# A change to a kernel

A Trainium2 kernel in raw Bass. Each change is traced through the code before it is run; then its result is given, and at the end why.

## The inputs

From the reference program:

~~~python
D_MODEL = 1024
BATCH = 1
SEQ = 256
DEPTH = 2
HEAD_DIM = 64
ROPE_THETA = 500000.0
ROT_DIM = HEAD_DIM // 4
GRID_W = 64
EPS = 1e-6
NEG_INF = -1e30
QBLK = 128
A_HEADS = 3 * D_MODEL // (4 * HEAD_DIM)
A_WIDTH = A_HEADS * HEAD_DIM
A_PATTERNS = ((128, 1), (512, 4), (2048, 16))
B_GROUP_DIM = 64
B_GROUPS = D_MODEL // (4 * B_GROUP_DIM)
B_WIDTH = B_GROUPS * B_GROUP_DIM
B_CHUNK = 128
EVEN_IN = 3 * A_WIDTH + 2 * B_WIDTH
C_HEADS = D_MODEL // (2 * HEAD_DIM)
C_Q_RANK = D_MODEL // 4
C_KV_RANK = D_MODEL // 8
C_NOPE = HEAD_DIM
C_ROPE = HEAD_DIM // 2
C_V = HEAD_DIM
D_HEADS = D_MODEL // (2 * HEAD_DIM)
D_KV_HEADS = 2
D_GROUP = D_HEADS // D_KV_HEADS
D_THETA = 10000.0
ODD_IN = C_Q_RANK + C_KV_RANK + C_ROPE + (D_HEADS + 2 * D_KV_HEADS) * HEAD_DIM
N_EXPERTS = 16
EC_FACTOR = 2
EXPERT_FF = 512
N_Q_HEADS = 8
N_KV_HEADS = 2
GROUP = N_Q_HEADS // N_KV_HEADS
WINDOW = 128
ATTN_BLOCK = WINDOW
Q_WIDTH = N_Q_HEADS * HEAD_DIM
KV_WIDTH = N_KV_HEADS * HEAD_DIM
def setup_inputs(seed=0):
    out = dict(first_inputs(seed))
    for name, value in second_inputs(seed + 1).items():
        if name != "x":
            out[name + "_2"] = value
    return out
def setup_inputs(seed=0):
    import zlib
    import numpy as np
    out = dict(_drawn_inputs(seed))
    spreads = {}
    factors = {'even_gmlp_norm': 2.966,
     'even_b_spatial': 2.881,
     'odd_cq_norm': 8.0,
     'odd_ckv_norm': 8.0,
     'odd_dq_norm': 8.0,
     'odd_dk_norm': 8.0,
     'norm_ffn1_2': 4.677,
     'norm_mix_2': 3.495,
     'norm_ffn2_2': 5.541,
     'attn_sinks_2': 18.126,
     'conv_ln_g_2': 22.343,
     'conv_ln_b_2': 23.126,
     'gate_a_b_2': 51.319,
     'gate_x_b_2': 33.801,
     'norm_final_2': 22.141,
     'conv_b_b_2': 8.0,
     'lru_conv_b_2': 4.944,
     'rel_bias_2': 3.226}
    for name, (base, spread) in spreads.items():
        noise = np.random.default_rng([zlib.crc32(name.encode()), seed]).standard_normal(out[name].shape)
        drawn = base * np.exp(spread * noise) if base else spread * noise
        out[name] = jnp.asarray(drawn.astype(out[name].dtype))
    for name, factor in factors.items():
        out[name] = (out[name] * factor).astype(out[name].dtype)
    return out
~~~

## The kernel

This version passes the check below. Parts that the changes do not touch are left out, as marked.

~~~python
from contextlib import ExitStack
import concourse.bass as bass
import numpy as np
from concourse import mybir
F32 = mybir.dt.float32
F32R = mybir.dt.float32r
ACT = mybir.ActivationFunctionType
ALU = mybir.AluOpType
AX = mybir.AxisListType
P = 128
T = 256
NT = T // P
D = 1024
KD = D // P
SLOT = 4096
RING = 6
EPS, LN_EPS = 1e-6, 1e-5
# ... lines 18 to 25 left out
HD = 64
A_HEADS, C_HEADS, G_HEADS, S_HEADS = 12, 8, 8, 8
C_DIM = 96
# ... lines 29 to 33 left out
START, N_SLOTS = {}, 0
# ... lines 35 to 42 left out
def columns(parts):
    at, out = 0, {}
# ... lines 45 to 50 left out
SPAN = 512
def build(nc, stream, params, consts, buckets, final_rows, x_in, out):
    ctx = ExitStack()
    with ctx:
        def sb(name, shape, dt=F32):
            return ctx.enter_context(nc.sbuf_tensor(name, shape, dt))
        def sem(name):
            return ctx.enter_context(nc.semaphore(name))
# ... lines 59 to 69 left out
        work = sb("work", [P, 14848])
        stat = sb("stat", [P, 256])
        ones = sb("ones", [E, T])
        bank = [ctx.enter_context(nc.psum_tensor(f"bank{i}", [P, 512], F32)) for i in range(8)]
        spread = nc.dram_tensor("spread", [8, SPAN], F32)
        def pc(name):
            return par[:, PCOL[name][0]:PCOL[name][1]]
# ... lines 77 to 80 left out
        W = work
        def region(at, shape):
            n = int(np.prod(shape))
            ap = W[:, at:at + n]
            if len(shape) == 2:
                return ap.rearrange("p (a b) -> p a b", a=shape[0])
            if len(shape) == 3:
                return ap.rearrange("p (a b c) -> p a b c", a=shape[0], b=shape[1])
            return ap
# ... lines 90 to 92 left out
        norm_lo, cat_lo = part("norm_lo", cat_base, 0, [KD, T]), part("cat_lo", xn_base, 0, [KD, T])
        act_hi, act_lo = part("act_hi", work_base, 3072, [2, T]), part("act_lo", work_base, 3584, [2, T])
# ... lines 95 to 101 stand in the diff
        x_loaded = sem("x_loaded")
        slot_in = [sem(f"slot_in{i}") for i in range(RING)]
# ... lines 104 to 108 left out
        power_in = sem("power_in")
        power_out = sem("power_out")
# ... lines 111 to 113 left out
        turn_src = sem("turn_src")
        proj_done = [sem("proj0_done"), sem("proj1_done")]
        proj_free = [sem("proj0_free"), sem("proj1_free")]
        dve_step = sem("dve_step")
        gelu_done = sem("gelu_done")
        gating_in = sem("gating_in")
# ... lines 120 to 125 stand in the diff
        heads_done = sem("heads_done")
        norm_done = sem("norm_done")
# ... lines 128 to 169 left out
        def ge(eng, s, v):
            if v > 0:
                eng.wait_ge(s, v)
        def slot(n):
            return ring[:, n % RING, :]
        def loaded(eng, n):
            eng.wait_ge(slot_in[n % RING], 16 * (n // RING + 1))
        def used(eng, n):
            eng.wait_ge(slot_used[n % RING], n // RING + 1)
# ... lines 179 to 181 left out
        def step(eng, ins):
            ins.then_inc(dve_step, 1)
            dve_steps[0] += 1
            eng.wait_ge(dve_step, dve_steps[0])
        def norm_groups(q):
            groups = []
            for b in range(4):
                pieces = [(xn[:, t, (2 * b + kk) * P:(2 * b + kk + 1) * P], kk * T + t * P, P, P)
                          for kk in range(2) for t in range(NT)]
                outs = [(hT[:, 2 * b + kk, :], (P, kk * T, T), gains[:, q, 2 * b + kk:2 * b + kk + 1])
                        for kk in range(2)]
                groups.append((pieces, outs))
            return groups
# ... lines 195 to 215 left out
        late = region(13824, (4, T))
        qkA = [late[:, b, :] if b < 4 else
               uA[:, b // 2 % 2, A_QK + 512 * (b // 8) + b % 2 * T:A_QK + 512 * (b // 8) + (b % 2 + 1) * T] for b in range(12)]
# ... lines 219 to 232 stand in the diff
             [(cT[:, k, :], (P, k * T, T), cg[:, k:k + 1]) for k in range(2)]),
            ([(uC[:, t, 256:384], t * P, P, P) for t in range(NT)], [(cT[:, 2, :], (P, 0, T), cg[:, 2:3])]),
        ]
        C2_GROUPS = pair_groups(
# ... lines 237 to 244 stand in the diff
        gluf = W[:, 1536:1536 + 4 * (T + KW - 1)]
        gate_s = region(2680, (2, T))
        qkS = region(3192, (6, T))
        bias_s = region(4728, (S_HEADS, 2 * T))
        rows_s = region(TMP - 1024, (S_HEADS, 2 * T))
        conv_s = [cat[:, c // 2, 512 + (c % 2) * T:512 + (c % 2 + 1) * T] for c in range(4)]
        onehot = W[0:32, 8824:8824 + SPAN]
# ... lines 252 to 258 stand in the diff
        pad_rf = W[:, 2048:2048 + KD * (T + LW - 1)]
        rec = region(4120, (KD, T))
        dec = region(6168, (KD, T))
# ... lines 262 to 279 left out
        top8 = W[0:E, 11296:11304]
        posT = region(11304, (NT, E))
        silu_f = region(2048, (2, T))
# ... lines 283 to 289 stand in the diff
            TURN_AT[name] = (len(TURNS), len(TURNS) + len(groups))
            TURNS += groups
        SPLIT_TURNS = ("n0", "cat_a", "n2", "n4", "cat_s", "n6", "n7", "n9")
        TURN_DONE, totals = [], {}
        for name, (first, end) in TURN_AT.items():
# ... lines 295 to 298 left out
        def turn_pe(pe, name, lo=0, hi=None):
            first, end = TURN_AT[name]
            for g in range(first + lo, end if hi is None else first + hi):
                if g >= 4:
                    pe.wait_ge(*TURN_DONE[g - 4])
                for src, at, rows, cols in TURNS[g][0]:
                    last = nc.tensor.transpose(bank[g % 4][0:rows, at:at + cols], src, ident)
                last.then_inc(turned, 1)
        def turn_evac(eng, which, name):
            for g in range(*TURN_AT[name]):
                if g % 2 != which:
                    continue
                eng.wait_ge(turned, g + 1)
                for dst, (rows, at, n), gain in TURNS[g][1]:
                    src = bank[g % 4][0:rows, at:at + n]
                    if which == 0:
                        last = nc.scalar.activation(dst, src, ACT.Copy, scale=1.0 if gain is None else gain)
                    elif gain is None:
                        last = nc.vector.tensor_copy(dst, src)
                    else:
                        last = nc.vector.tensor_scalar(dst, src, gain, None, ALU.mult)
                last.then_inc(turn_out[which], 1)
        CAT_FROM = {"cat_a": 3, "cat_s": 2}
        def split_evac(eng, which, name, j):
            g = TURN_AT[name][0] + j - CAT_FROM.get(name, 0)
            if which == 0:
                eng.wait_ge(turned, g + 1)
            else:
                eng.wait_ge(turn_hi, TURN_DONE[g][1])
            low = cat_lo if name.startswith("cat") else norm_lo
            for kk in range(2):
                k = 2 * j + kk
                src, high = bank[g % 4][:, kk * T:(kk + 1) * T], hT_hi[:, k, :]
                gain = None if name.startswith("cat") else gains[:, int(name[1:]), k:k + 1]
# ... lines 333 to 339 left out
            last.then_inc(turn_lo if which else turn_hi, 1)
        def turns_out(eng, name):
            first, end = TURN_AT[name]
            for g in range(max(first, end - 2), end):
                eng.wait_ge(*TURN_DONE[g])
# ... lines 345 to 370 left out
        def split_high(act, name, u, it=0):
# ... lines 372 to 376 left out
            nc.scalar.activation(high_buf(name, u), raw_unit(name, u), ACT.Copy).then_inc(hi_done, 1)
# ... lines 378 to 391 left out
        PROJ, PROJ_AT = [], {}
        SPLIT_PROJ = {"a_in": "n0", "a_out": "cat_a", "c_in": "n2", "c_out": "cat_c", "s_out": "cat_s", "r_out": None}
        TURNED_FROM = {"cat_a": 3, "cat_c": 4, "cat_s": 2}
        def left_ready(pe, name, j):
# ... lines 396 to 400 left out
            else:
                pe.wait_ge(*TURN_DONE[TURN_AT[turns][0] + j - TURNED_FROM.get(turns, 0)])
        def plain(n, width, last=True):
            w = slot(n).rearrange("p (k n) -> p k n", k=KD)
            return (n, KD, lambda k: w[:, k, 0:width], lambda k, t: hT[:, k, t * P:(t + 1) * P], width, last)
# ... lines 406 to 408 left out
        def stage(name, items):
            PROJ_AT[name] = (len(PROJ), len(PROJ) + len(items))
            PROJ.extend(items)
        n = START["a_in"]
# ... lines 413 to 419 stand in the diff
        stage("c_out", [plain(START["c_out"] + c, 512) for c in range(2)])
        n = START["s_in"]
        stage("s_in", [plain(n + 2, 512), plain(n + 3, 256)])
        stage("s_out", [plain(START["s_out"] + c, 512) for c in range(2)])
        stage("r_out", [plain(START["r_out"] + c, 512) for c in range(2)])
        LAST_ADDS = {PROJ_AT[s][1] - 1 for s in ("a_out", "c_out", "s_out", "r_out")}
        def split_stage(m):
            for name in SPLIT_PROJ:
                first, end = PROJ_AT[name]
# ... lines 429 to 446 stand in the diff
                                              start=(k == 0), stop=(k == tiles - 1))
                    if t == 1 and last_use:
                        release(mm, n)
                    else:
                        mm.then_inc(proj_done[t], 1)
        def split_proj_pe(pe, name, after=None):
            first, end = PROJ_AT[name]
            left_lo = norm_lo if name in ("a_in", "c_in") else cat_lo
            for m in range(first, end):
# ... lines 456 to 479 left out
                for j in range(4):
# ... lines 481 to 493 left out
                    for kk in range(2):
                        for t in range(NT):
                            mm = nc.tensor.matmul(proj_bank(m, t)[:, 0:width], hT_hi[:, 2 * j + kk, t * P:(t + 1) * P],
# ... lines 497 to 505 stand in the diff
                if j == 2 and midway is not None:
                    midway()
                if name != "a_out" and j >= TURNED_FROM.get(SPLIT_PROJ[name], 0):
                    split_evac(eng, which, SPLIT_PROJ[name], j)
                if j >= EARLY or name not in STAGE_AFTER.values():
                    part_of(eng, name, j)
            for m in range(first, end):
# ... lines 513 to 519 stand in the diff
        def proj_out(eng, m, t):
            if split_stage(m):
                name, c = split_stage(m)
                eng.wait_ge(unit_used, UNIT_BASE[name] + 4 * c + 4)
            elif t == 1 and PROJ[m][5]:
                used(eng, PROJ[m][0])
# ... lines 526 to 535 stand in the diff
        def proj_copy(eng, name, t, dst):
            first, end = PROJ_AT[name]
            for m in range(first, end):
                proj_copy_one(eng, m, t, dst(m - first))
        def projected(eng, name):
            m = PROJ_AT[name][1] - 1
            eng.wait_ge(proj_free[0], freed(m, 0))
            eng.wait_ge(proj_free[1], freed(m, 1))
        def residual_add(v, name):
            first, end = PROJ_AT[name]
            for m in range(first, end):
                for t in range(NT):
                    early = m == end - 1 and t == 0 and name in TAILS
                    if early:
                        v.wait_ge(tail_done, TAILS.index(name) + 1)
# ... lines 551 to 553 left out
                    add = nc.vector.tensor_tensor(xs, proj_bank(m, t)[:, :], xs, ALU.add)
                    if early:
                        add.then_inc(x_half, 1)
                    else:
                        add.then_inc(x_ready if m == end - 1 and t == 1 else proj_free[t], 1)
        X_SOURCE = [(x_loaded, 16), (x_ready, 1), (scatter_added, 4), (x_ready, 2), (scatter_added, 8), (x_ready, 3),
                    (x_ready, 4), (x_ready, 5), (x_ready, 6), (x_ready, 7), (x_ready, 8), (x_ready, 9)]
# ... lines 561 to 567 stand in the diff
        def norm_act(act, p, name=None):
            act.wait_ge(*((x_half, X_HALF[p]) if p in X_HALF else X_SOURCE[p]))
            squares = W[:, D:2 * D]
            nc.scalar.activation(squares, x[:, 0, :], ACT.Square, accum_out=stat[:, SS:SS + 1]).then_inc(sq_done, 1)
# ... lines 572 to 575 left out
            if name is not None:
                act.wait_ge(power_out, POWERS[name] + 1)
                nc.scalar.activation(xn[:, 0, :], x[:, 0, :], ACT.Copy, scale=stat[:, RS:RS + 1]).then_inc(xn_done[0], 1)
        def power_pool(pool, name, src, dst, w):
            pool.wait_ge(power_in, POWERS[name] + 1)
            nc.gpsimd.tensor_tensor(stat[:, dst:dst + w], stat[:, src:src + w], cc("half")[:, 0:w],
                                    ALU.pow).then_inc(power_out, 1)
        def norm_root(v, p, name):
            v.wait_ge(*X_SOURCE[p])
            nc.vector.tensor_tensor_reduce(xn[:, 1, :], x[:, 1, :], x[:, 1, :], 1.0, 0.0, ALU.mult, ALU.add,
                                           stat[:, SS + 1:SS + 2]).then_inc(sq_done, 1)
            v.wait_ge(sq_done, 2 * (p + 1))
            nc.vector.tensor_scalar(stat[:, MS:MS + 2], stat[:, SS:SS + 2], 1.0 / D, EPS, ALU.mult,
                                    ALU.add).then_inc(power_in, 1)
            v.wait_ge(power_out, POWERS[name] + 1)
        def norm_dve(v, p, q):
            norm_root(v, p, f"n{q}")
            nc.vector.tensor_scalar(xn[:, 1, :], x[:, 1, :], stat[:, RS + 1:RS + 2], None, ALU.mult).then_inc(xn_done[1], 1)
# ... lines 594 to 613 left out
        def half_rows(h):
            return slice(64 * (h % 2), 64 * (h % 2) + 64)
        band = cc("band")
        HEADS = {
# ... lines 618 to 626 stand in the diff
                   lambda s, h=h: uS[:, s, 640 + (h // 4) * HD:640 + (h // 4 + 1) * HD],
                   HD ** -0.5, lambda t, h=h: bias_s[:, h, t * T:(t + 1) * T]) for h in range(S_HEADS)],
        }
        PAIRS = {name: len(heads) // 2 for name, heads in HEADS.items()}
        PAIR_AT = {"a": 0, "c": PAIRS["a"], "s": PAIRS["a"] + PAIRS["c"]}
        SINK_NEG = 216
        def pair_stat(g, what):
            at = 20 * (g % 3) + 4 * ("top", "sums", "sink", "sink_exp", "rsum").index(what)
# ... lines 635 to 637 left out
        def scores_pe(pe, name, i):
            g, heads = PAIR_AT[name] + i, HEADS[name][2 * i:2 * i + 2]
# ... lines 640 to 655 left out
        def weigh_pe(pe, name, i):
            g, heads = PAIR_AT[name] + i, HEADS[name][2 * i:2 * i + 2]
            ge(pe, cat_low, g - 1)
            for s in range(NT):
                for hh in range(2):
                    if s == 0:
                        pe.wait_ge(probsT_done, 2 * g + hh + 1)
                    at = hh * NT * T + s * T
# ... lines 664 to 667 left out
        def attend_pe(pe, name, between=None):
            n = PAIRS[name]
            scores_pe(pe, name, 0)
            scores_pe(pe, name, 1)
            if between is not None:
                between()
            for i in range(n):
                if i + 2 < n:
                    scores_pe(pe, name, i + 2)
                turn_probs_pe(pe, name, i)
                if i >= 1:
                    weigh_pe(pe, name, i - 1)
            weigh_pe(pe, name, n - 1)
        def exp_act(act, name, i):
            g, heads = PAIR_AT[name] + i, HEADS[name][2 * i:2 * i + 2]
            act.wait_ge(masked_done, g + 1)
            top, sums = pair_stat(g, "top"), pair_stat(g, "sums")
            for hh, head in enumerate(heads):
                for t in range(NT):
                    row, c = PROBS[name][:, g % 3, hh, t * T:(t + 1) * T], 2 * hh + t
                    masked = head[4] is not None
                    src = row if masked else score_bank(g, hh)[:, t * T:(t + 1) * T]
# ... lines 690 to 694 left out
        def probsT_act(act, name, i):
            g = PAIR_AT[name] + i
            ge(act, heads_done, g - 1)
            for hh in range(2):
                act.wait_ge(probs_turned, 2 * g + hh + 1)
                nc.scalar.activation(PROBS_T[name][:, g % 2, hh * 512:(hh + 1) * 512], bank[hh][:, :],
                                     ACT.Copy).then_inc(probsT_done, 1)
        def heads_hi_act(act, name, i):
            g = PAIR_AT[name] + i
            act.wait_ge(heads_done, g + 1)
            nc.scalar.activation(hT_hi[:, i, :], bank[2 + g % 2][:, 0:T], ACT.Copy).then_inc(cat_hi, 1)
        def attend_act(act, name, between=None):
            n = PAIRS[name]
            for i in range(n):
                exp_act(act, name, i)
                if i == 0 and between is not None:
                    between()
                if i >= 1:
                    probsT_act(act, name, i - 1)
                if i >= 2:
                    heads_hi_act(act, name, i - 2)
            probsT_act(act, name, n - 1)
            heads_hi_act(act, name, n - 2)
            heads_hi_act(act, name, n - 1)
        def masked_dve(v, name, i):
            g, heads = PAIR_AT[name] + i, HEADS[name][2 * i:2 * i + 2]
# ... lines 721 to 759 left out
        def attend_dve(v, name, between=None, first=None):
            n = PAIRS[name]
            masked_dve(v, name, 0)
            masked_dve(v, name, 1)
            if first is not None:
                first()
            for i in range(n):
                norm_probs_dve(v, name, i)
                if i + 2 < n:
                    masked_dve(v, name, i + 2)
                if i >= 2:
                    heads_lo_dve(v, name, i - 2)
                if between is not None:
                    between(i)
            heads_lo_dve(v, name, n - 2)
            heads_lo_dve(v, name, n - 1)
        def rope(v, items, half, signal=None, at=TMP, scratch=W):
            temps = []
            for view, cos, sin in items:
# ... lines 779 to 783 left out
                for lo in range(0, r, 2 * half):
                    mid, hi = lo + half, lo + 2 * half
# ... lines 786 to 802 left out
        def a_mix_dve(v):
            def gate_norm():
                v.wait_ge(gelu_done, 1)
                v.wait_ge(params_in, 16)
                sq = xnf[:, 1536:2048].rearrange("p (t c) -> p t c", t=NT)
# ... lines 808 to 810 left out
                nc.vector.tensor_scalar(stat[:, 80:88], stat[:, 80:88], 1.0 / HD, EPS, ALU.mult,
                                        ALU.add).then_inc(power_in, 1)
            def gate_scale():
                v.wait_ge(power_out, POWERS["gmlp"] + 1)
# ... lines 815 to 819 left out
                nc.vector.tensor_tensor(gate_v, gate_v, pc("gmlp").unsqueeze(1).to_broadcast([P, NT, 256]),
                                        ALU.mult).then_inc(gating_in, 1)
            def rotate():
                v.wait_ge(proj_free[0], freed(A_IN + 3, 0))
                v.wait_ge(proj_free[1], freed(A_IN + 3, 1))
# ... lines 825 to 827 left out
            def gate_product():
# ... lines 829 to 833 left out
                last.then_inc(turn_src, 1)
            def after(c):
                if c == 1:
                    gate_norm()
                elif c == 2:
                    gate_scale()
                elif c == 3:
                    rotate()
                    gate_product()
                elif c == 4:
                    turn_evac(v, 1, "a")
# ... lines 845 to 848 left out
        def a_mix_act(act):
            def after(c):
                if c == 0:
                    act.wait_ge(proj_free[0], freed(A_IN, 0))
                    act.wait_ge(proj_free[1], freed(A_IN, 1))
                    nc.scalar.activation(uA[:, :, A_Z:A_QK], uA[:, :, A_Z:A_QK], ACT.Gelu_apprx_tanh).then_inc(gelu_done, 1)
                elif c == 4:
                    turn_evac(act, 0, "a")
            split_proj(act, 0, "a_in", a_in_dst(0), after=after)
# ... lines 858 to 864 stand in the diff
                    wsT = pc("wsT").rearrange("p (g q) -> p g q", g=4)
                    for g in range(4):
                        mm = nc.tensor.matmul(bank[0][:, g * P:(g + 1) * P], wsT[:, g, :], gate_v[:, :, g * HD:(g + 1) * HD],
                                              start=True, stop=True)
                    mm.then_inc(gating_done, 1)
                elif c == 4:
                    pe.wait_ge(turn_src, 2)
                    turn_pe(pe, "a")
# ... lines 873 to 878 left out
            attend_pe(pe, "a", gated_turn)
# ... lines 880 to 964 stand in the diff
        def moe_pe(pe, l, n0):
# ... lines 966 to 1096 left out
        def moe_dve(v, l, n0):
# ... lines 1098 to 1108 left out
            src, dst = scan_a, scan_b
            for _ in range(CAP // 8):
                step(v, nc.vector.max(top8, src))
                step(v, nc.vector.match_replace(dst, top8, src, -1.0))
                src, dst = dst, src
# ... lines 1114 to 1297 left out
        def s_mix_pe(pe):
            n0 = START["s_in"]
            pe.wait_ge(bucket_in, 32)
            nc.tensor.matmul(bank[0][0:8, :], pc("relb")[0:32, :], onehot, start=True, stop=True).then_inc(spread_done, 1)
# ... lines 1302 to 1323 left out
            pe.wait_ge(turn_src, 6)
# ... lines 1325 to 1337 left out
        def s_mix_act(act):
            n0 = START["s_in"]
# ... lines 1340 to 1342 left out
            for t in range(NT):
                src = bass.AP(tensor=spread, offset=P - P * t, ap=[[1, P], [SPAN, S_HEADS], [1, T]])
                act.dma_start(rows_s[:, :, t * T:(t + 1) * T], src).then_inc(rows_in, 16)
# ... lines 1346 to 1353 left out
            for h in range(S_HEADS):
                act.wait_ge(bias_done, h + 1)
                nc.scalar.activation(bias_s[:, h, :], bank[4 + h % 4][:, :], ACT.Copy, scale=HD ** 0.5).then_inc(bias_out, 1)
# ... lines 1357 to 1362 left out
        def s_mix_dve(v):
# ... lines 1364 to 1368 left out
            nc.vector.tensor_tensor(spread_sb, bank[0][0:8, :], off_mask, ALU.add).then_inc(spread_ready, 1)
# ... lines 1370 to 1392 left out
            taps(28, 84)
            proj_copy(v, "s_in", 1, lambda c: (uS[:, 1, 0:512], uS[:, 1, 512:768])[c])
# ... lines 1395 to 1401 stand in the diff
            attend_dve(v, "s", lambda i: taps(104 + 5 * i, 109 + 5 * i))
            v.wait_ge(conv_turned, 1)
# ... lines 1404 to 1409 left out
            nc.vector.tensor_scalar(stat[:, 80:84], stat[:, 148:152], LN_EPS, None, ALU.add).then_inc(power_in, 1)
            v.wait_ge(power_out, POWERS["ln"] + 1)
# ... lines 1412 to 1424 left out
        def r_mix_pe(pe):
            n0 = START["r_in"]
# ... lines 1427 to 1461 left out
        def r_mix_act(act):
            n0 = START["r_in"]
            act.wait_ge(rec_dve, 1)
            nc.scalar.activation(stat[:, 176:184], stat[:, 168:176], ACT.Exp).then_inc(rec_act, 1)
            act.wait_ge(rec_dve, 2)
            nc.scalar.activation(stat[:, 192:200], stat[:, 184:192], ACT.Ln).then_inc(rec_act, 1)
# ... lines 1468 to 1476 left out
        def r_gates_act(act):
# ... lines 1478 to 1490 left out
            nc.scalar.activation(spare, dec, ACT.Square).then_inc(rec_act, 1)
# ... lines 1492 to 1495 left out
            for j in range(4):
# ... lines 1497 to 1499 left out
                nc.scalar.activation(hT_hi[:, 2 * j:2 * j + 2, :], tnh[:, 2 * j:2 * j + 2, :], ACT.Copy).then_inc(rec_hi, 1)
            for u in range(2, 8):
                split_high(act, "r_out", u)
        def r_mix_dve(v):
            n0 = START["r_in"]
            v.wait_ge(x_ready, 7)
            e, u, ln, d, z = stat[:, 176:184], stat[:, 184:192], stat[:, 192:200], stat[:, 200:208], stat[:, 208:216]
# ... lines 1507 to 1525 left out
            for g in range(4):
# ... lines 1527 to 1533 left out
                for i in range(2 * LW):
                    j, k = i // 2, 2 * g + i % 2
                    src = pad_r[:, k, j:j + T]
# ... lines 1537 to 1668 left out
            final_norm(v, 11, 1)
        @block.gpsimd
# ... lines 1671 to 1677 stand in the diff
                if name == "n3":
                    moe_pool(pool, 1)
# ... lines 1680 to 1758 left out
def weight_stream(i):
    s = np.zeros((N_SLOTS, P, SLOT), np.float32)
    def put(n, pieces):
        w, at = s[n].reshape(P, KD, 512), 0
# ... lines 1763 to 1788 left out
    put(n, [w[:, 0:416]])
    put(n + 1, [w[:, 416:928]])
# ... lines 1791 to 1797 stand in the diff
    w, n = i["even_w_in_2"][0], START["s_in"]
    a, g = (lambda c: w[:, 768 + c * P:896 + c * P]), (lambda c: w[:, 1280 + c * P:1408 + c * P])
# ... lines 1800 to 1829 left out
~~~

## The check

Each version is built for the chip and then run in the instruction-level simulator with its race detector on. The run must end, and the outputs must be finite and agree with the reference within bounds. A version can fail by a data race, a semaphore race, a deadlock, NaN or inf, wrong values, a read of memory that it has not written, or a refusal by the build. The simulator fills memory that was never written with NaN and refuses most reads of bytes that still belong to an earlier tile. The race detector takes semaphore waits and drains, with what follows from them, as order. Queue order serves between TensorE's matmuls and transposes, except in the row-tile case below; on another engine it does not order a compute instruction's write after an earlier compute instruction's read, whatever the distance. It also counts as data races, when nothing orders them, two engines on one PSUM bank and 32-partition quadrant, reads included; two matmuls from different row tiles of one tiling mode into one bank and quadrant; and two Pool instructions in which different Q7 cores both read or both write the same 16 partitions, the cores being counted from each operand's start partition. A wait on an engine's compute instruction covers its earlier compute instructions. Most reads of SBUF or PSUM bytes last written under another tensor's name are refused, padding included.

## Change 1, to the kernel above

~~~diff
--- before.py
+++ after.py
@@ -95,7 +95,7 @@
         unit_hi, unit_lo = part("unit_hi", work_base, 5632, [SPLIT, UNIT]), part("unit_lo", work_base, 9728, [SPLIT, UNIT])
         few_hi, few_lo = part("few_hi", cat_base, 0, [2, UNIT]), part("few_lo", work_base, 12312, [2, UNIT])
         TMP = 14848 - 3072
-        PROBS = {"a": region(8704, (3, 2, NT * T)), "c": region(TMP, (3, 2, NT * T)), "s": region(TMP, (3, 2, NT * T))}
+        PROBS = {"a": region(8704, (3, 2, NT * T)), "c": region(9728, (3, 2, NT * T)), "s": region(TMP, (3, 2, NT * T))}
         PROBS_T = {"a": region(11776, (2, 2 * NT * T)), "s": region(9728, (2, 2 * NT * T)), "c": cat}
         const_in = sem("const_in")
         params_in = sem("params_in")
@@ -120,6 +120,8 @@
         gating_done = sem("gating_done")
         scores_done = sem("scores_done")
         masked_done = sem("masked_done")
+        squared = sem("squared")
+        heads_out = sem("heads_out")
         probs_done = sem("probs_done")
         probs_turned = sem("probs_turned")
         probsT_done = sem("probsT_done")
@@ -219,14 +221,17 @@
         A_GROUPS = pair_groups([(lambda t, b=b: uA[:, t, A_QK + b * P:A_QK + (b + 1) * P], P, qkA[b]) for b in range(12)])
         uC = region(0, (NT, 1280))
         upq = region(2560, (NT, 768))
-        upkv = region(4096, (NT, D))
-        qcT = region(6144, (C_HEADS, T))
-        kcT = region(8192, (C_HEADS, T))
-        dT = region(10240, (6, T))
-        cT = region(TMP, (3, T))
+        kc = region(4096, (NT, C_HEADS, C_DIM))
+        vC = region(13824, (NT, 512))
+        qcT = region(5632, (C_HEADS, T))
+        kcT = region(7680, (C_HEADS, T))
+        dT = [uC[:, b % 2, 512 + b // 2 * T:512 + (b // 2 + 1) * T] if b < 4 else uC[:, b % 2, 0:T] for b in range(6)]
         xnf = xn[:, :, :].rearrange("p a b -> p (a b)")
-        kc = xnf[:, 0:1536].rearrange("p (t h c) -> p t h c", t=NT, h=C_HEADS)
-        dkk = xnf[:, 1536:2048].rearrange("p (t h c) -> p t h c", t=NT, h=4)
+        cT = xnf[:, 0:768].rearrange("p (k t) -> p k t", k=3)
+        dkk = xnf[:, 768:1280].rearrange("p (t h c) -> p t h c", t=NT, h=4)
+        dkkS = xnf[:, 1536:2048].rearrange("p (t h c) -> p t h c", t=NT, h=4)
+        sq_q = vC
+        sq_k = xnf[:, 1792:2048].rearrange("p (t c) -> p t c", t=NT)
         cg = pc("cgain")
         C1_GROUPS = [
             ([(uC[:, t, k * P:(k + 1) * P], k * T + t * P, P, P) for k in range(2) for t in range(NT)],
@@ -237,8 +242,8 @@
             [(lambda t, h=h: upq[:, t, h * C_DIM:(h + 1) * C_DIM], C_DIM, qcT[0:C_DIM, h, :]) for h in range(C_HEADS)]
             + [(lambda t, h=h: kc[:, t, h, :], C_DIM, kcT[0:C_DIM, h, :]) for h in range(C_HEADS)])
         C3_GROUPS = pair_groups(
-            [(lambda t, b=b: uC[:, t, 512 + b * P:640 + b * P], P, dT[:, b, :]) for b in range(4)]
-            + [(lambda t, b=b: dkk[:, t, 2 * b:2 * b + 2, :].rearrange("p a b -> p (a b)"), P, dT[:, 4 + b, :])
+            [(lambda t, b=b: uC[:, t, 512 + b * P:640 + b * P], P, dT[b]) for b in range(4)]
+            + [(lambda t, b=b: dkk[:, t, 2 * b:2 * b + 2, :].rearrange("p a b -> p (a b)"), P, dT[4 + b])
                for b in range(2)])
         uS = region(0, (NT, 768))
         glu = region(1536, (4, T + KW - 1))
@@ -252,7 +257,7 @@
         off_mask = W[0:8, 9336:9336 + SPAN]
         spread_sb = W[0:8, 9848:9848 + SPAN]
         S1_GROUPS = pair_groups([(lambda t, b=b: uS[:, t, b * P:(b + 1) * P], P, qkS[:, b, :]) for b in range(4)]
-                                + [(lambda t, b=b: dkk[:, t, 2 * b:2 * b + 2, :].rearrange("p a b -> p (a b)"), P,
+                                + [(lambda t, b=b: dkkS[:, t, 2 * b:2 * b + 2, :].rearrange("p a b -> p (a b)"), P,
                                     qkS[:, 4 + b, :]) for b in range(2)])
         gate_r = region(0, (KD, T))
         pad_r = region(2048, (KD, T + LW - 1))
@@ -283,7 +288,7 @@
         act_f = region(2560, (2, T))
         TURNS, TURN_AT = [], {}
         for name, groups in (("n0", norm_groups(0)), ("a", A_GROUPS), ("cat_a", gated_group()), ("n1", norm_groups(1)),
-                             ("n2", norm_groups(2)), ("c1", C1_GROUPS), ("c3", C3_GROUPS), ("c2", C2_GROUPS),
+                             ("n2", norm_groups(2)), ("c1", C1_GROUPS), ("c2", C2_GROUPS), ("c3", C3_GROUPS),
                              ("n3", norm_groups(3)), ("n4", norm_groups(4)), ("n5", norm_groups(5)),
                              ("s1", S1_GROUPS), ("cat_s", cat_groups(2)), ("n6", norm_groups(6)),
                              ("n7", norm_groups(7)), ("n8", norm_groups(8)), ("n9", norm_groups(9))):
@@ -413,7 +418,7 @@
         stage("a_in", [plain(n + c, 512 if c < 5 else 256) for c in range(6)])
         stage("a_out", [plain(START["a_out"] + c, 512) for c in range(2)])
         n = START["c_in"]
-        stage("c_in", [plain(n, 512), plain(n + 1, 512), plain(n + 2, 256)])
+        stage("c_in", [plain(n, 416), plain(n + 1, 512), plain(n + 2, 256)])
         n = START["c_up"]
         stage("c_up", [up(n, 2, 0, 0, 768, 512, False), up(n, 2, 0, 512, 768, 256, False),
                        up(n, 1, 2, 1536, 0, 512, False), up(n, 1, 2, 2048, 0, 512, True)])
@@ -429,18 +434,17 @@
                 if first <= m < end:
                     return name, m - first
             return None
-        def late_up(m):
-            return PROJ_AT["c_up"][0] + 2 <= m < PROJ_AT["c_up"][1]
+        UNCOUNTED = (PROJ_AT["c_in"][0] + 1, PROJ_AT["c_in"][0] + 2)
         def proj_bank(m, t):
-            return bank[(4 if split_stage(m) or late_up(m) else 0) + 2 * t + m % 2]
+            return bank[(4 if split_stage(m) else 0) + 2 * t + m % 2]
         def freed(m, t):
-            return sum(1 for i in range(m + 1) if not (i in LAST_ADDS and (t == 1 or split_stage(i)[0] in TAILS)))
+            return sum(1 for i in range(m + 1) if i not in UNCOUNTED and not (i in LAST_ADDS and (t == 1 or split_stage(i)[0] in TAILS)))
         def proj_pe(pe, name):
             for m in range(*PROJ_AT[name]):
                 n, tiles, rhs, lhs, width, last_use = PROJ[m]
                 loaded(pe, n)
                 for t in range(NT):
-                    if m >= 2 and not late_up(m):
+                    if m >= 2 and m not in (PROJ_AT["c_up"][0], PROJ_AT["c_up"][0] + 1):
                         ge(pe, proj_free[t], freed(m - 2, t))
                     for k in range(tiles):
                         mm = nc.tensor.matmul(proj_bank(m, t)[:, 0:width], lhs(k, t), rhs(k),
@@ -497,9 +501,9 @@
                                                   low[:, kk, 0:width], start=False, stop=(j == 3 and kk == 1),
                                                   skip_group_check=True)
                     mm.then_inc(unit_used, 1)
-                if after is not None:
-                    after(m - first)
-        def split_proj(eng, which, name, dst=None, midway=None, after=None):
+                    if after is not None:
+                        after(m - first, j)
+        def split_proj(eng, which, name, dst=None, midway=None, after=None, among=None):
             first, end = PROJ_AT[name]
             part_of = split_low if which else split_high
             for j in range(4):
@@ -513,7 +517,9 @@
                 if m + 1 < end:
                     for j in range(4):
                         part_of(eng, name, 4 * (m + 1 - first) + j)
-                if dst is not None:
+                        if among is not None:
+                            among(m - first, j)
+                if dst is not None and dst(m - first) is not None:
                     proj_copy_one(eng, m, which, dst(m - first))
                 if after is not None:
                     after(m - first)
@@ -526,10 +532,12 @@
             else:
                 eng.wait_ge(proj_done[t], sum(1 for i in range(m + 1)
                                               if not (t == 1 and PROJ[i][5]) and split_stage(i) is None))
-        def proj_copy_one(eng, m, t, dst):
+        def proj_copy_one(eng, m, t, dst, scalar=None):
             proj_out(eng, m, t)
             src = proj_bank(m, t)[:, 0:PROJ[m][4]]
-            if t == 0:
+            if len(dst.shape) == 3:
+                src = src.rearrange("p (h c) -> p h c", h=dst.shape[1])
+            if t == 0 or scalar:
                 nc.scalar.activation(dst, src, ACT.Copy).then_inc(proj_free[t], 1)
             else:
                 nc.vector.tensor_copy(dst, src).then_inc(proj_free[t], 1)
@@ -561,7 +569,7 @@
         TAILS = ["a_out", "c_out", "ffn0", "s_out", "ffn1", "ffn2", "ffn3"]
         X_HALF = {1: 1, 3: 2, 6: 3, 7: 4, 8: 5, 9: 6, 11: 7}
         POWERS = {name: i for i, name in enumerate(
-            ["n0", "gmlp", "n1", "n2", "latents", "heads", "n3", "f0", "n4", "n5", "ln", "n6", "n7", "n8", "n9", "f1"])}
+            ["n0", "gmlp", "n1", "n2", "latents", "heads_q", "heads_k", "n3", "f0", "n4", "n5", "ln", "n6", "n7", "n8", "n9", "f1"])}
         SS, MS, RS = 64, 66, 68
         STAGE_AFTER = {"n2": "c_in", "n4": "ffn0", "n6": "ffn1", "n7": "ffn2", "n9": "ffn3"}
         EARLY = 2
@@ -618,9 +626,9 @@
             "a": [(qkA[h // 2][half_rows(h), :], qkA[6 + h // 2][half_rows(h), :],
                    lambda s, h=h: uA[:, s, A_V + h * HD:A_V + (h + 1) * HD], HD ** -0.5, lambda t: band[:, t * T:(t + 1) * T])
                   for h in range(A_HEADS)],
-            "c": [(qcT[0:C_DIM, h, :], kcT[0:C_DIM, h, :], lambda s, h=h: upkv[:, s, h * P + HD:(h + 1) * P],
+            "c": [(qcT[0:C_DIM, h, :], kcT[0:C_DIM, h, :], lambda s, h=h: vC[:, s, h * HD:(h + 1) * HD],
                    C_DIM ** -0.5, None) for h in range(C_HEADS)]
-                 + [(dT[half_rows(h), h // 2, :], dT[half_rows(h), 4 + h // 4, :],
+                 + [(dT[h // 2][half_rows(h), :], dT[4 + h // 4][half_rows(h), :],
                      lambda s, h=h: uC[:, s, 1152 + (h // 4) * HD:1152 + (h // 4 + 1) * HD],
                      HD ** -0.5, None) for h in range(G_HEADS)],
             "s": [(qkS[half_rows(h), h // 2, :], qkS[half_rows(h), 4 + h // 4, :],
@@ -858,7 +866,9 @@
             attend_act(act, "a", lambda: split_evac(act, 0, "cat_a", 3))
             split_proj(act, 0, "a_out")
         def a_mix_pe(pe):
-            def after(c):
+            def after(c, j):
+                if j < 3:
+                    return
                 if c == 3:
                     pe.wait_ge(params_in, 16)
                     pe.wait_ge(gating_in, 1)
@@ -880,85 +890,137 @@
             split_proj_pe(pe, "a_out")
         ropeC = cc("ropeC").rearrange("p (n t c) -> p n t c", n=2, t=NT)
         ropeD = cc("ropeD").rearrange("p (n t c) -> p n t c", n=2, t=NT)
+        C_IN = PROJ_AT["c_in"][0]
+        def c_up_dst(t):
+            return lambda c: (upq[:, t, 0:512], upq[:, t, 512:768], kc[:, t, :, 0:HD], vC[:, t, :])[c]
         def c_mix_dve(v):
-            split_proj(v, 1, "c_in", lambda c: uC[:, 1, c * 512:c * 512 + PROJ[PROJ_AT["c_in"][0] + c][4]])
-            projected(v, "c_in")
-            sq = W[:, 6144:6144 + 2304].rearrange("p (t c) -> p t c", t=NT)
-            step(v, nc.vector.tensor_tensor(sq[:, :, 0:384], uC[:, :, 0:384], uC[:, :, 0:384], ALU.mult))
-            nc.vector.tensor_reduce(stat[:, 80:82], sq[:, :, 0:256], AX.X, ALU.add)
-            step(v, nc.vector.tensor_reduce(stat[:, 82:84], sq[:, :, 256:384], AX.X, ALU.add))
-            nc.vector.tensor_scalar(stat[:, 80:82], stat[:, 80:82], 1.0 / 256, EPS, ALU.mult, ALU.add)
-            nc.vector.tensor_scalar(stat[:, 82:84], stat[:, 82:84], 1.0 / 128, EPS, ALU.mult,
-                                    ALU.add).then_inc(power_in, 1)
-            last = nc.vector.tensor_tensor(sq[:, :, 512:1152], uC[:, :, 512:1152], uC[:, :, 512:1152], ALU.mult)
-            v.wait_ge(power_out, POWERS["latents"] + 1)
-            for t in range(NT):
-                nc.vector.tensor_scalar(uC[:, t, 0:256], uC[:, t, 0:256], stat[:, 104 + t:105 + t], None, ALU.mult)
-                last = nc.vector.tensor_scalar(uC[:, t, 256:384], uC[:, t, 256:384], stat[:, 106 + t:107 + t], None,
-                                               ALU.mult)
-            last.then_inc(turn_src, 1)
-            v.wait_ge(turn_src, 3)
-            for t in range(NT):
-                last = nc.vector.tensor_reduce(stat[:, 84 + 10 * t:94 + 10 * t],
-                                               sq[:, t, 512:1152].rearrange("p (h c) -> p h c", c=HD), AX.X, ALU.add)
-            step(v, last)
-            nc.vector.tensor_scalar(stat[:, 84:104], stat[:, 84:104], 1.0 / HD, EPS, ALU.mult,
-                                    ALU.add).then_inc(power_in, 1)
-            turn_evac(v, 1, "c1")
-            v.wait_ge(power_out, POWERS["heads"] + 1)
-            for t in range(NT):
-                dv = uC[:, t, 512:1152].rearrange("p (h c) -> p h c", c=HD)
-                last = nc.vector.tensor_tensor(dv, dv, stat[:, 108 + 10 * t:118 + 10 * t].unsqueeze(2)
-                                               .to_broadcast([P, 10, HD]), ALU.mult)
-            step(v, last)
-            step(v, nc.vector.tensor_tensor(uC[:, :, 512:1152], uC[:, :, 512:1152],
-                                            pc("dgain").unsqueeze(1).to_broadcast([P, NT, 640]), ALU.mult))
-            for t in range(NT):
-                rope(v, [(uC[:, t, 512:1152].rearrange("p (h c) -> p h c", c=HD), ropeD[:, 0, t, :],
-                          ropeD[:, 1, t, :])], 16, at=6144)
-                for b in range(4):
-                    last = nc.vector.tensor_copy(dkk[:, t, b, :], uC[:, t, 1024 + (b // 2) * HD:1088 + (b // 2) * HD])
-            last.then_inc(turn_src, 1)
-            turns_out(v, "c1")
-            proj_copy(v, "c_up", 1, lambda c: (upq[:, 1, 0:512], upq[:, 1, 512:768], upkv[:, 1, 0:512],
-                                               upkv[:, 1, 512:1024])[c])
-            projected(v, "c_up")
-            for t in range(NT):
-                rope(v, [(upq[:, t, :].rearrange("p (h c) -> p h c", c=C_DIM)[:, :, HD:C_DIM], ropeC[:, 0, t, :],
-                          ropeC[:, 1, t, :]),
-                         (uC[:, t, 384:416].unsqueeze(1), ropeC[:, 0, t, :], ropeC[:, 1, t, :])], 16)
-            for t in range(NT):
-                nc.vector.tensor_copy(kc[:, t, :, 0:HD], upkv[:, t, :].rearrange("p (h c) -> p h c", h=8)[:, :, 0:HD])
-                last = nc.vector.tensor_copy(kc[:, t, :, HD:C_DIM],
-                                             uC[:, t, 384:416].unsqueeze(1).to_broadcast([P, C_HEADS, C_DIM - HD]))
-            last.then_inc(turn_src, 1)
-            turn_evac(v, 1, "c3")
+            def latents():
+                v.wait_ge(proj_free[0], freed(C_IN, 0))
+                v.wait_ge(proj_free[1], freed(C_IN, 1))
+                for t in range(NT):
+                    for i, cols in enumerate((slice(0, 256), slice(256, 384))):
+                        last = nc.vector.tensor_tensor_reduce(xnf[:, 768 + 384 * t + cols.start:768 + 384 * t + cols.stop], uC[:, t, cols],
+                                                              uC[:, t, cols], 1.0, 0.0, ALU.mult, ALU.add,
+                                                              stat[:, 80 + 2 * i + t:81 + 2 * i + t])
+                step(v, last)
+                nc.vector.tensor_scalar(stat[:, 80:82], stat[:, 80:82], 1.0 / 256, EPS, ALU.mult, ALU.add)
+                nc.vector.tensor_scalar(stat[:, 82:84], stat[:, 82:84], 1.0 / 128, EPS, ALU.mult,
+                                        ALU.add).then_inc(power_in, 1)
+                for t in range(NT):
+                    rope(v, [(uC[:, t, 384:416].unsqueeze(1), ropeC[:, 0, t, :], ropeC[:, 1, t, :])], 16, at=1536 + 64 * t, scratch=xnf)
+                for t in range(NT):
+                    nc.vector.tensor_copy(kc[:, t, :, HD:C_DIM],
+                                          uC[:, t, 384:416].unsqueeze(1).to_broadcast([P, C_HEADS, C_DIM - HD]))
+                v.wait_ge(power_out, POWERS["latents"] + 1)
+                for t in range(NT):
+                    nc.vector.tensor_scalar(uC[:, t, 0:256], uC[:, t, 0:256], stat[:, 104 + t:105 + t], None, ALU.mult)
+                    last = nc.vector.tensor_scalar(uC[:, t, 256:384], uC[:, t, 256:384], stat[:, 106 + t:107 + t], None,
+                                                   ALU.mult)
+                last.then_inc(turn_src, 1)
+            def gained(t, c):
+                at, n = (512, 512) if c == 1 else (1024, P)
+                v.wait_ge(squared, 2 * (c - 1) + t + 1)
+                gain = nc.vector.tensor_tensor(uC[:, t, at:at + n], proj_bank(C_IN + c, t)[:, 0:n],
+                                               pc("dgain")[:, at - 512:at - 512 + n], ALU.mult)
+                return gain.then_inc(heads_out, 1)
+            def head_rope(t, lo, hi):
+                rope(v, [(uC[:, t, lo:hi].rearrange("p (h c) -> p h c", c=HD), ropeD[:, 0, t, :], ropeD[:, 1, t, :])],
+                     16, at=768, scratch=xnf)
+            def queries():
+                for t in range(NT):
+                    gained(t, 1)
+                v.wait_ge(squared, 2)
+                step(v, nc.vector.tensor_reduce(stat[:, 84:100], sq_q.rearrange("p t (h c) -> p (t h) c", c=HD), AX.X,
+                                                ALU.add))
+                nc.vector.tensor_scalar(stat[:, 84:100], stat[:, 84:100], 1.0 / HD, EPS, ALU.mult,
+                                        ALU.add).then_inc(power_in, 1)
+                v.wait_ge(heads_out, NT)
+                head_rope(0, 512, 1024)
+                v.wait_ge(proj_free[0], freed(C_IN + 3 + 1, 0))
+                v.wait_ge(proj_free[1], freed(C_IN + 3 + 1, 1))
+                for t in range(NT):
+                    rope(v, [(upq[:, t, :].rearrange("p (h c) -> p h c", c=C_DIM)[:, :, HD:C_DIM], ropeC[:, 0, t, :],
+                              ropeC[:, 1, t, :])], 16, turn_src if t else None, at=768 + 512 * t, scratch=xnf)
+                v.wait_ge(turn_src, 4)
+                head_rope(1, 512, 1024)
+                v.wait_ge(power_out, POWERS["heads_q"] + 1)
+                for t in range(NT):
+                    dv = uC[:, t, 512:1024].rearrange("p (h c) -> p h c", c=HD)
+                    nc.vector.tensor_tensor(dv, dv, stat[:, 108 + 8 * t:116 + 8 * t].unsqueeze(2)
+                                            .to_broadcast([P, 8, HD]), ALU.mult)
+            def keys():
+                for t in range(NT):
+                    gained(t, 2)
+                step(v, nc.vector.tensor_reduce(stat[:, 100:104], sq_k.rearrange("p t (h c) -> p (t h) c", c=HD), AX.X,
+                                                ALU.add))
+                nc.vector.tensor_scalar(stat[:, 100:104], stat[:, 100:104], 1.0 / HD, EPS, ALU.mult,
+                                        ALU.add).then_inc(power_in, 1)
+                v.wait_ge(heads_out, 2 * NT)
+                for t in range(NT):
+                    head_rope(t, 1024, 1152)
+                v.wait_ge(power_out, POWERS["heads_k"] + 1)
+                for t in range(NT):
+                    for b in range(4):
+                        at = 1024 + (b // 2) * HD
+                        last = nc.vector.tensor_scalar(dkk[:, t, b, :], uC[:, t, at:at + HD],
+                                                       stat[:, 124 + 2 * t + b // 2:125 + 2 * t + b // 2], None, ALU.mult)
+                last.then_inc(turn_src, 1)
+            def after(c):
+                (latents, queries, keys)[c]()
+            def among(c, j):
+                if c == 1 and j == 2:
+                    turn_evac(v, 1, "c1")
+            split_proj(v, 1, "c_in", lambda c: None if c else uC[:, 1, 0:416], after=after, among=among)
             turn_evac(v, 1, "c2")
-            attend_dve(v, "c")
+            attend_dve(v, "c", first=lambda: turn_evac(v, 1, "c3"))
             split_proj(v, 1, "c_out")
             residual_add(v, "c_out")
         def c_mix_act(act):
-            split_proj(act, 0, "c_in", lambda c: uC[:, 0, c * 512:c * 512 + PROJ[PROJ_AT["c_in"][0] + c][4]])
-            turn_evac(act, 0, "c1")
-            proj_copy(act, "c_up", 0, lambda c: (upq[:, 0, 0:512], upq[:, 0, 512:768], upkv[:, 0, 0:512],
-                                                 upkv[:, 0, 512:1024])[c])
-            turn_evac(act, 0, "c3")
+            def squares(c):
+                n = 512 if c == 1 else P
+                for t in range(NT):
+                    src = proj_bank(C_IN + c, t)
+                    proj_out(act, C_IN + c, t)
+                    last = nc.scalar.activation((sq_q if c == 1 else sq_k)[:, t, :], src[:, 0:n], ACT.Square)
+                    if c == 2:
+                        last = nc.scalar.activation(uC[:, t, 1152:1280], src[:, P:2 * P], ACT.Copy)
+                    last.then_inc(squared, 1)
+            def after(c):
+                if c == 1:
+                    squares(1)
+                    for m in range(*PROJ_AT["c_up"]):
+                        if m == PROJ_AT["c_up"][1] - 1:
+                            act.wait_ge(power_in, POWERS["heads_q"] + 1)
+                        for t in range(NT):
+                            proj_copy_one(act, m, t, c_up_dst(t)(m - PROJ_AT["c_up"][0]), scalar=True)
+                elif c == 2:
+                    squares(2)
+            def among(c, j):
+                if c == 1 and j == 2:
+                    turn_evac(act, 0, "c1")
+            split_proj(act, 0, "c_in", lambda c: None if c else uC[:, 0, 0:416], after=after, among=among)
             turn_evac(act, 0, "c2")
-            attend_act(act, "c")
+            attend_act(act, "c", lambda: turn_evac(act, 0, "c3"))
             split_proj(act, 0, "c_out")
         def c_mix_pe(pe):
-            split_proj_pe(pe, "c_in")
-            pe.wait_ge(turn_src, 3)
-            turn_pe(pe, "c1")
-            turns_out(pe, "c1")
-            proj_pe(pe, "c_up")
+            def after(c, j):
+                if c == 1 and j == 2:
+                    pe.wait_ge(turn_src, 3)
+                    turn_pe(pe, "c1")
+                elif c == 1 and j == 3:
+                    turns_out(pe, "c1")
+                    proj_pe(pe, "c_up")
+            split_proj_pe(pe, "c_in", after)
             projected(pe, "c_up")
             pe.wait_ge(turn_src, 4)
-            turn_pe(pe, "c3")
-            pe.wait_ge(turn_src, 5)
             turn_pe(pe, "c2")
             turns_out(pe, "c2")
-            attend_pe(pe, "c")
+            pe.wait_ge(heads_out, 2 * NT)
+            def head_turn():
+                pe.wait_ge(turn_src, 5)
+                turn_pe(pe, "c3")
+                turns_out(pe, "c3")
+            attend_pe(pe, "c", head_turn)
             split_proj_pe(pe, "c_out")
         router = pc("router").rearrange("p (l k e) -> p l k e", l=2, k=KD)
         iota = cc("iota")
@@ -1395,7 +1457,7 @@
             projected(v, "s_in")
             for t in range(NT):
                 for b in range(4):
-                    last = nc.vector.tensor_copy(dkk[:, t, b, :], uS[:, t, 512 + (b // 2) * HD:576 + (b // 2) * HD])
+                    last = nc.vector.tensor_copy(dkkS[:, t, b, :], uS[:, t, 512 + (b // 2) * HD:576 + (b // 2) * HD])
             last.then_inc(turn_src, 1)
             taps(84, 104)
             turn_evac(v, 1, "s1")
@@ -1671,7 +1733,7 @@
         def _(pool):
             pool.wait_ge(const_in, 32)
             for name in POWERS:
-                src, dst, w = {"gmlp": (80, 104, 8), "latents": (80, 104, 4), "heads": (84, 108, 20), "ln": (80, 104, 4)}.get(name, (MS, RS, 2))
+                src, dst, w = {"gmlp": (80, 104, 8), "latents": (80, 104, 4), "heads_q": (84, 108, 16), "heads_k": (100, 124, 4), "ln": (80, 104, 4)}.get(name, (MS, RS, 2))
                 power_pool(pool, name, src, dst, w)
                 if name == "n1":
                     moe_pool(pool, 0)
@@ -1791,7 +1853,7 @@
     put(n + 2, [w[:, 928:1184]])
     n = START["c_up"]
     s[n][:, 0:1536].reshape(P, 2, 768)[:] = i["odd_w_cq_up"][0].reshape(2, P, 768).transpose(1, 0, 2)
-    s[n][:, 1536:2560] = i["odd_w_ckv_up"][0]
+    s[n][:, 1536:2560] = i["odd_w_ckv_up"][0].reshape(P, C_HEADS, 2, HD).transpose(0, 2, 1, 3).reshape(P, D)
     wide("c_out", i["odd_w_out"][0])
     experts("moe1", 1)
     ffn("ffn0", i["ffn1_wg_2"][0], i["ffn1_wu_2"][0], i["ffn1_wd_2"][0])
~~~

### Trace

**Step 1. Hunks in order.**
- PROBS "c" moves to W 9728..12800.
- Semaphores `squared` and `heads_out` are added.
- `kc` takes W 4096..5632 and `vC` takes 13824..14848. `qcT` is 5632.., `kcT` 7680..9728. `dT` lies inside `uC`; `cT`, `dkk` and `sq_k` lie in `xnf`; `sq_q` aliases `vC`; `dkkS` is for the s stage.
- C3 uses list `dT`, and c2 now turns before c3.
- The first c_in item is 416 wide.
- `UNCOUNTED` leaves two c_in items out of `freed`; c_up moves to banks 0..3.
- The PE `after` runs per unit j, `among` is added, and `dst` may be None.
- `proj_copy_one` takes 3-D targets and a `scalar` flag.
- POWERS splits "heads" in two, with matching Pool columns.
- The c mix is rewritten on three engines; kv weight columns are regrouped.

**Step 2. Numbering and banks.** a_in is m=0..5, a_out 6..7, c_in 8..10, c_up 11..14, c_out 15..16. From `(4 if split_stage(m) else 0) + 2 * t + m % 2`: m=8 uses banks 4,6; m=9 uses 5,7; m=10 uses 4,6; m=11 and 13 use 1,3; m=12 and 14 use 0,2. Turn groups: n0 0..3, a 4..9, cat_a 10 if `gated_group` is one group, n1 11..14, n2 15..18, c1 19..20 (banks 3,0), c2 21..28, c3 29..31 (banks 1,2,3).

**Step 3. May c_up 11 and 12 skip the `proj_free` wait?** `turns_out(pe, "c1")` precedes `proj_pe` and waits for both c1 groups. The n2 groups were evacuated before c_in could consume them. Items 13 and 14 wait for `freed(11)` and `freed(12)`, incremented by `proj_copy_one(..., scalar=True)` on ScalarE for both t. Items 9 and 10 increment no `proj_free`, since `dst` is None, which matches `UNCOUNTED`. The counts agree. On `proj_free[1]`, VectorE's increment for m=8 precedes `latents`, hence `turn_src` 3, the c1 turn and every ScalarE increment.

**Step 4. Does the interleaving deadlock?** PE runs units 4, 5, 6 and increments `unit_used`, then waits `turn_src` 3. VectorE reaches `latents` after the low parts of units 4..7 and the m=8 copy. ScalarE's m=8 copy needs only PE's first item. With four unit buffers, the parts of units 8..10 need units 4..6 used, which PE counted before its turn. Then `among(1, 2)` evacuates c1 on both engines. Unit 11 needs unit 7, which PE runs at j=3 before `turns_out`. ScalarE does `squares(1)` and copies 11..13, then waits `power_in` 6. VectorE gives that after `gained` and the reduction, before it waits on `freed(12)`. PE's item 14 needs `freed(12)` only. No cycle forms.

**Step 5. PSUM sharing in squares/gained.** ScalarE reads bank 5, then 7. `gained(0,1)` reads bank 5 after `squared` 1 and `gained(1,1)` bank 7 after `squared` 2. For c=2, the increment sits on the Copy after the Square, so `squared` 3 and 4 cover both reads. Scores may take banks 4..7, and `pe.wait_ge(heads_out, 2 * NT)` precedes `attend_pe`. Since `gained` waited on `squared`, ScalarE's reads are covered too. The PE wait before m=10 rewrites banks 4,6 is among left-out lines.

**Step 6. vC used as sq_q.** Squares are written by ScalarE and reduced under `step`; `power_in` then rises. `act.wait_ge(power_in, POWERS["heads_q"] + 1)` stands before item 14 overwrites `vC`. That wait orders the overwrite.

**Step 7. xnf layout.** `cT` is 0..768. The latent squares run 768 + 384t, ending at 1536. Latent ropes start at 1536 and 1600. `head_rope` starts at 768; two 512-wide temporaries would end at 1792, where `sq_k` starts. The `upq` ropes at 768 and 1280 would also end at 1792. The temporaries' shape is in lines left out, but every spacing equals twice the view. `dkk` (768..1280) is written after the stepped ropes. Does a rope without `signal` end in a wait? The old code copied `uC` right after such a rope, while the second `upq` rope signals `turn_src` and is followed by `wait_ge(turn_src, 4)`. The body itself is unseen.

`heads_lo_dve` later fills `cat_lo` on the same bytes. Before that, VectorE's c3 evacuation waits for group 31, so PE has finished reading `dkk`, and item 14 finished with `cT`.

**Step 8. dT written over its own source.** Group 29 reads `uC` 512..768 of both t and writes `dT[0]`, `dT[1]`, which are exactly columns 512..768 of t=0 and t=1. Group 30 does the same with 768..1024. Group 31 reads `dkk` and writes columns 0..256, the latents that c1 consumed. Evacuation waits `turned` g+1, after all four transposes of the group. No group writes another's source.

**Step 9. The c3 turn inside attention.** PE issues scores 0 and 1, then waits `turn_src` 5 from `keys`, which VectorE ran before attending. VectorE does `masked_dve` 0 and 1, then evacuates 29 and 31. ScalarE does `exp_act` 0, then evacuates 30. `turns_out` waits for groups 30 and 31, and 31's count covers 29, before probabilities use banks 0 and 1. Pairs using `dT` start at i=4. `TURN_DONE` follows the TURNS order c1, c2, c3, the order of evacuation on each engine.

**Step 10. W overlaps.** `unit_hi` is 5632.. and `unit_lo` 9728..13824 if SPLIT times UNIT is 4096. `qcT`, `kcT` and PROBS "c" cover those bytes, but c2 evacuation waits on PE transposes issued after the last c_in unit, whose matmuls consumed both parts. `uC`, `upq`, `kc` and `vC` lie outside. c_out's parts follow the attention loops on both engines.

**Step 11. c2 inputs.** `projected(pe, "c_up")` covers ScalarE's `upq` and `kc[:, t, :, 0:HD]`. `turn_src` 4 covers the rope and VectorE's earlier `kc` tail. `turn_src` totals 5 as before, so s_mix's wait for 6 holds.

**Step 12. Arithmetic.** Gain, rope, then a per-head factor equals the old result, because rope is linear and the squares come from raw PSUM. Sums sit at 84+8t+h, powers at 108+8t+h; keys use 100+2t+h and 124+2t+h, matching Pool's (84,108,16) and (100,124,4). `dgain` slices are 0..512 and 512..640. Weights as [2, 8, 64] put all nope columns at 1536 and all v at 2048, matching `kc` and `vC`. The 416-wide item matches `put(n, [w[:, 0:416]])`; columns 416..512 of `uC` have no reader.

**Step 13. Operand legality.** `gained` has one PSUM input, which the Trainium skill's PSUM page allows for VectorE (at most one). The Square and Copy on ScalarE read PSUM. The `kc` target gets a source split by `h=8`, 512 = 8 × 64. The Pool touches only `stat`.

**Step 14. Weighing.** No fault was found in printed lines. The riskiest new access is c3's evacuation over its own source, closed by `eng.wait_ge(turned, g + 1)`; next is `vC` over `sq_q`, closed by the `power_in` wait. Residual doubt lies in the left-out body of `rope` and the waits of `split_proj_pe`. The forecast is a pass.

Verdict before the run: it passes the check (chance of passing: 82 in 100).

### Result

The version passed the check. It also gave the right result on a Trainium2 chip.

## Why change 1 passed

A near version failed with a data race:

~~~text
RaceCondition: Single-core race (core 0)
WRITE(work) without proper synchronization with prior op READ(work) which is DVE instruction #343, but this WRITE is only synchronized with DVE instructions through #339.
Prior Instruction I-2337 : DVE TensorReduce wait:S[squared]>=2 out=[dt.float32@stat_set+84:[[256, 128], [1, 16]]] in=[dt.float32@work_set+13824:[[14848, 128], [64, 16], [1, 64]]] op=AluOpType.add axis=AxisListType.X  update:S[dve_step]++1
Current Instruction I-480 : ACT Activation wait:S[proj0_done]>=4 out=[dt.float32@work_set+13824:[[14848, 128], [1, 512]]] in=[dt.float32@bank0_set:[[512, 128], [1, 512]], 0, 1, 0] func=ActivationFunctionType.Copy  update:S[proj0_free]++1
~~~

From that version to this one:

~~~diff
--- before.py
+++ after.py
@@ -942,4 +942,5 @@
                     rope(v, [(upq[:, t, :].rearrange("p (h c) -> p h c", c=C_DIM)[:, :, HD:C_DIM], ropeC[:, 0, t, :],
                               ropeC[:, 1, t, :])], 16, turn_src if t else None, at=768 + 512 * t, scratch=xnf)
+                v.wait_ge(turn_src, 4)
                 head_rope(1, 512, 1024)
                 v.wait_ge(power_out, POWERS["heads_q"] + 1)
@@ -989,4 +990,6 @@
                     squares(1)
                     for m in range(*PROJ_AT["c_up"]):
+                        if m == PROJ_AT["c_up"][1] - 1:
+                            act.wait_ge(power_in, POWERS["heads_q"] + 1)
                         for t in range(NT):
                             proj_copy_one(act, m, t, c_up_dst(t)(m - PROJ_AT["c_up"][0]), scalar=True)
@@ -1009,4 +1012,5 @@
                     proj_pe(pe, "c_up")
             split_proj_pe(pe, "c_in", after)
+            projected(pe, "c_up")
             pe.wait_ge(turn_src, 4)
             turn_pe(pe, "c2")
~~~

The riskiest place is `sq_q = vC`. ScalarE's `squares(1)` fills work 13824..14848, VectorE reduces those bytes into `stat[:, 84:100]`, and ScalarE then overwrites them with c_up item 14.

In the near version that last copy waited for `proj0_done` >= 4. Items 11 to 14 make that count, so it orders the copy after PE's matmul but says nothing about VectorE's reduction. The message names this pair: DVE TensorReduce reading `work_set+13824` after `squared` >= 2, and an ACT Activation writing the same offset. The write was ordered only with DVE instructions through #339, and the read is #343.

Three waits differ, and the one that orders this pair is `act.wait_ge(power_in, POWERS["heads_q"] + 1)`. The other two, `v.wait_ge(turn_src, 4)` on VectorE and `projected(pe, "c_up")` on PE, do not hold ScalarE's copy back until the reduction is done. "heads_q" is entry 5, so the wait is for 6. The sixth increment comes from the `tensor_scalar` on `stat[:, 84:100]`, which is issued after `step` has waited for the reduction to finish. The wait stands before both of item 14's copies, so t=0 and t=1 are both covered.

The deciding rule is that a write on one engine needs a semaphore path from the other engine's earlier read. The message shows it, and the skill's architecture page says engines synchronize only through semaphores.

The trace in hindsight. Step 6 decided it: it found the aliasing of `vC` and `sq_q` and closed it with the `power_in` wait, the hazard on which the near version failed. Step 14 ranked it second, behind the c3 evacuation.

Step 13 is false in "The Pool touches only `stat`": `power_pool` also reads `cc("half")[:, 0:w]`, with w now 16 and 4.

Step 4 relied on four unit buffers, step 7 on rope temporaries, step 8 on `pair_groups`, and steps 5 and 9 on score banks, all left out. The pass settles for the simulator the doubts about the `rope` body and the waits in `split_proj_pe`.

To carry over. When a change lets a scratch buffer share bytes with a later result, check that the engine writing the result waits on a semaphore raised after the other engine's last read of the scratch; a wait on the matmul feeding the result does not by itself order that read.
